# A change to a kernel

A Trainium2 kernel in raw Bass. Each change is traced through the code before it is run; then its result is given, and at the end why.

## The inputs

From the reference program:

~~~python
D_MODEL = 1024
BATCH = 1
SEQ = 1024
DEPTH = 2
DEC_BATCH = 8
DEC_SEQ = 4
PAST_LEN = 2048
PAGE_SIZE = 128
N_A_LAYERS = DEPTH // 2
N_B_LAYERS = DEPTH - N_A_LAYERS
GLA_HEADS = 4
GLA_DK = D_MODEL // (2 * GLA_HEADS)
GLA_DV = D_MODEL // GLA_HEADS
GLA_QK = GLA_HEADS * GLA_DK
GLA_VD = GLA_HEADS * GLA_DV
GLA_GATE_RANK = 16
GLA_GATE_TAU = 16.0
GLA_CHUNK = 64
GLA_SPLITS = (GLA_QK, 2 * GLA_QK, 2 * GLA_QK + GLA_VD, 2 * GLA_QK + 2 * GLA_VD)
GLA_IN = 2 * GLA_QK + 2 * GLA_VD + GLA_GATE_RANK
ATT_HEAD_DIM = 64
ATT_HEADS = D_MODEL // ATT_HEAD_DIM
ATT_KV_HEADS = max(1, ATT_HEADS // 8)
ATT_GROUP = ATT_HEADS // ATT_KV_HEADS
D_ATT = ATT_HEADS * ATT_HEAD_DIM
KV_W = ATT_KV_HEADS * ATT_HEAD_DIM
WINDOW = 128
WIN_BUF = min(WINDOW, PAST_LEN)
N_BUCKETS = 32
MAX_DISTANCE = 128
D_FF = 2816
CONV_W = 3
EPS = 1e-6
kernel_name = 'yoco_gla_swa_sink_convffn_step'
_drawn_inputs = setup_inputs
def setup_inputs(seed: int = 0) -> dict:
    key = jax.random.key(seed)
    keys = list(jax.random.split(key, 32))
    def nrm(shape, scale):
        return scale * jax.random.normal(keys.pop(), shape, jnp.float32)
    def gain(shape):
        return 1.0 + 0.05 * jax.random.normal(keys.pop(), shape, jnp.float32)
    out = {}
    out['x_prompt'] = nrm((BATCH, SEQ, D_MODEL), 1.0)
    out['x_sample'] = nrm((DEC_BATCH, DEC_SEQ, D_MODEL), 1.0)
    out['state_gla'] = nrm((N_A_LAYERS, DEC_BATCH, GLA_HEADS, GLA_DK, GLA_DV), 0.5)
    out['cache_conv'] = nrm((DEPTH, DEC_BATCH, CONV_W - 1, D_FF), 1.0)
    out['cache_k_win'] = nrm((DEC_BATCH, WIN_BUF, ATT_KV_HEADS, ATT_HEAD_DIM), 1.0)
    out['cache_v_win'] = nrm((DEC_BATCH, WIN_BUF, ATT_KV_HEADS, ATT_HEAD_DIM), 1.0)
    out['g_mix_pre'] = gain((DEPTH, D_MODEL))
    out['g_mix_post'] = gain((DEPTH, D_MODEL))
    out['g_ffn_pre'] = gain((DEPTH, D_MODEL))
    out['g_ffn_post'] = gain((DEPTH, D_MODEL))
    out['w_in_a'] = nrm((N_A_LAYERS, D_MODEL, GLA_IN), D_MODEL ** -0.5)
    out['w_gate_up'] = nrm((N_A_LAYERS, GLA_GATE_RANK, GLA_QK), GLA_GATE_RANK ** -0.5)
    out['b_gate'] = nrm((N_A_LAYERS, GLA_QK), 0.1)
    out['g_gla_out'] = gain((N_A_LAYERS, GLA_DV))
    out['w_out_a'] = nrm((N_A_LAYERS, GLA_VD, D_MODEL), GLA_VD ** -0.5)
    out['g_kv'] = gain((D_MODEL,))
    out['w_kv'] = nrm((D_MODEL, 2 * KV_W), D_MODEL ** -0.5)
    out['rel_bias'] = nrm((N_BUCKETS, ATT_HEADS), 0.5)
    out['w_q_b'] = nrm((N_B_LAYERS, D_MODEL, D_ATT), D_MODEL ** -0.5)
    out['sinks'] = nrm((N_B_LAYERS, ATT_HEADS), 0.5)
    out['w_o_b'] = nrm((N_B_LAYERS, D_ATT, D_MODEL), D_ATT ** -0.5)
    out['w_up'] = nrm((DEPTH, D_MODEL, 2 * D_FF), D_MODEL ** -0.5)
    out['conv_w'] = nrm((DEPTH, CONV_W, D_FF), CONV_W ** -0.5)
    out['conv_b'] = nrm((DEPTH, D_FF), 0.02)
    out['w_down'] = nrm((DEPTH, D_FF, D_MODEL), D_FF ** -0.5)
    return out
def setup_inputs(seed=0):
    import zlib
    import numpy as np
    out = dict(_drawn_inputs(seed))
    spreads = {}
    factors = {'sinks': 8.0, 'conv_b': 3.24}
    for name, (base, spread) in spreads.items():
        noise = np.random.default_rng([zlib.crc32(name.encode()), seed]).standard_normal(out[name].shape)
        drawn = base * np.exp(spread * noise) if base else spread * noise
        out[name] = __import__('jax').numpy.asarray(drawn.astype(out[name].dtype))
    for name, factor in factors.items():
        out[name] = (out[name] * factor).astype(out[name].dtype)
    return out
~~~

## The kernel

This version passes the check below. Parts that the changes do not touch are left out, as marked.

~~~python
import math
from contextlib import ExitStack
import numpy as np
import concourse.bass as bass
from concourse import mybir
fp32 = mybir.dt.float32
fp32r = mybir.dt.float32r
bf16 = mybir.dt.bfloat16
ALU = mybir.AluOpType
ACT = mybir.ActivationFunctionType
AX = mybir.AxisListType
P = 128
D = 1024
KT = D // P
# ... lines 15 to 26 left out
HD, NQ, NKV = 64, 16, 2
# ... lines 28 to 37 left out
RL = 383
# ... lines 39 to 51 left out
HP = 512
HB = HP // WIN
# ... lines 54 to 57 left out
KH = KT // 2
KV_TILE = 13
def weight_order():
    names, rows = [], []
# ... lines 62 to 111 left out
        X, p = divmod(q, 8)
        put(("aq", X, p), W_M1 + HW * (p // 4) + p % 4)
    def att_downs(k):
        X, d = divmod(k, 4)
# ... lines 116 to 137 left out
def build(nc, wall, xT, gains, ffnpar, wgate, state, kcT, vc, ck, cv, onehot, masks, smask, bmask,
# ... lines 139 to 141 left out
    r_dram = nc.dram_tensor("bias_scratch", [NQ * P * RL], fp32, kind="Internal").ap()
    names, rows = weight_order()
# ... lines 144 to 146 left out
    with ctx:
# ... lines 148 to 158 left out
        WX = [HALF[X][1] for X in range(2)]
        WM = WX[1]
        U_ = WM * 4
        AH = [place(f"act_hi{X}", [P, KT, WX[X]], fp32r) for X in range(2)]
        AL = [place(f"act_lo{X}", [P, KT, WX[X]], fp32r) for X in range(2)]
        ACC = [place(f"acc{X}", [P, KT, WX[X]]) for X in range(2)]
        NM_AT = at[0]
        NM = [place("normed0", [P, KH, WX[0]], offset=NM_AT), place("normed1", [P, KH, WX[1]])]
# ... lines 167 to 214 left out
        RB = place("bias_rows", [NQ, RL])
# ... lines 216 to 261 left out
        rb_full, rb_row, rb_out = sem("bias_row_full"), sem("bias_row_copied"), sem("bias_rows_out")
# ... lines 263 to 267 left out
        sq_done, ps_step, ps_done = sem("squares_done"), sem("squares_folded"), sem("squares_summed")
        ss_done, ms_done, rs_done = sem("square_sums_done"), sem("mean_squares_done"), sem("rstd_done")
        po_done, ha_done = sem("post_norm_done"), sem("residual_done")
        nm_done, ah_done, al_done = sem("pre_norm_done"), sem("act_hi_done"), sem("act_lo_done")
# ... lines 272 to 311 left out
        PASSES = [(0, 1)] + [(i, X) for i in range(1, 4) for X in range(2)] + [(4, 0)]
        NORMS = tally([(i, kind, X) for i, X in PASSES for kind in (("pre",), ("post", "pre"), ("post", "kv"), ("post", "pre"), ("post",))[i]])
        ACTS = tally([(i, kind, X) for i, X in PASSES for kind in (("pre",), ("pre",), ("kv", "mix"), ("pre",), ())[i]])
# ... lines 315 to 339 left out
        def w_load(sp, b):
            if b >= RAW:
                sp.wait_ge(w_lo, b - RAW + 1)
            sp.dma_start(WR[:, b % RAW], wall[rows[b]]).then_inc(w_in[b % RAW], 16)
        def w_round(act, b):
            if b < NW:
                act.wait_ge(w_in[b % RAW], 16 * (b // RAW) + 16)
                nc.scalar.activation(WH[:, b % RING], WR[:, b % RAW], ACT.Copy).then_inc(w_hi, 1)
# ... lines 348 to 356 left out
        def project(pe, X, b, c, bank, full, ks=range(KT)):
            o, n = CHUNKS[X][c]
            s = b % RING
            for k in ks:
                wh, wl = WH[:, s, k * P:(k + 1) * P], WL[:, s, k * P:(k + 1) * P]
                for w, a, first in ((wl, AH, True), (wh, AL, False), (wh, AH, False)):
                    last = nc.tensor.matmul(PS[:, bank, 0:n], w, a[X][:, k, o:o + n],
                                            start=(k == 0 and first), stop=(k == KT - 1 and w is wh and a is AH))
            if ks[-1] == KT - 1:
                last.then_inc(full, 1)
        FIRST, SECOND, ALL = range(0, KH), range(KH, KT), range(KT)
        def down_units(X, group=None):
# ... lines 369 to 371 left out
        def down_unit(pe, X, group, m, blocks, hi, lo, bank, free):
# ... lines 373 to 376 left out
            for t in range(2):
                s = blocks[t] % RING
                wh, wl = WH[:, s, n * P:(n + 1) * P], WL[:, s, n * P:(n + 1) * P]
                for x, (w, a) in enumerate(((wl, hi), (wh, lo), (wh, hi))):
                    last = nc.tensor.matmul(PS[:, bank, 0:w_], w, a[t][:, o:o + w_],
                                            start=(t == 0 and x == 0), stop=(t == 1 and x == 2))
            last.then_inc(dn_full, 1)
        def down_add(dve, X, group, m, bank, first):
            n, c = down_units(X, group)[m]
            o, w_ = CHUNKS[X][c]
            a = ACC[X][:, n, o:o + w_]
            dve.wait_ge(dn_full, DN[group] + m + 1)
            if first:
                nc.vector.tensor_copy(a, PS[:, bank, 0:w_]).then_inc(dn_add, 1)
            else:
# ... lines 392 to 399 stand in the diff
                act.wait_ge(dn_add, DN[LAST[i, X]] + (m + 1) * KH * len(CHUNKS[X]))
                prior = {(1, 0): (0, "pre", 1), (1, 1): (1, "pre", 0), (2, 0): (1, "pre", 1), (2, 1): (2, "mix", 0),
                         (3, 0): (2, "mix", 1), (3, 1): (3, "pre", 0), (4, 0): (3, "pre", 1)}[i, X]
                if m == 0:
                    act.wait_ge(al_done, 2 * ACTS[prior])
            elif i:
                act.wait_ge(ha_done, 4 * POSTS[i, X])
# ... lines 407 to 413 stand in the diff
            dve.wait_ge(sq_done, 2 * n - 1 + m)
            nc.vector.tensor_tensor(x[:, 0:2], x[:, 0:2], x[:, 2:4], ALU.add).then_inc(ps_step, 1)
            if m == 0:
                dve.wait_ge(ps_step, 3 * n - 2)
# ... lines 418 to 422 left out
                nc.vector.tensor_tensor(RS[X][:], RS[X][:], x[:, 0], ALU.add).then_inc(ps_done, 1)
        def pe_sum(pe, i, kind, X, bank):
            n = NORMS[i, kind, X]
            pe.wait_ge(ps_done, 2 * n)
# ... lines 427 to 436 stand in the diff
            return slice(2 * y, 2 * y + 2)
        def act_h_load(act, i, X, y):
            p = POSTS[i, X]
            if y < 2:
                act.wait_ge(ps_done, 2 * NORMS[i, "post", X])
# ... lines 442 to 445 left out
            for c, a, b, o in SEGS[X]:
                src = xT[c, :, pair(y), a:b] if i == 1 else h_dram[X][:, pair(y), o:o + b - a]
                act.dma_start(NM[X][:, pair(y % 2), o:o + b - a], src).then_inc(h_in[y % 2], 16)
        def act_h_store(act, i, X):
            act.wait_ge(ha_done, 4 * POSTS[i, X])
            act.dma_start(h_dram[X], ACC[X][:]).then_inc(h_out[X], 16)
        def dve_scale(dve, i, X, y):
            dve.wait_ge(rs_done, NORMS[i, "post", X])
            for n in (2 * y, 2 * y + 1):
                last = nc.vector.scalar_tensor_tensor(ACC[X][:, n], ACC[X][:, n], col(POST_G[i] + n), RS[X][:], ALU.mult, ALU.mult)
            last.then_inc(po_done, 1)
        def dve_residual(dve, i, X, y):
# ... lines 458 to 460 left out
            a = ACC[X][:, pair(y)]
            nc.vector.tensor_tensor(a, a, NM[X][:, pair(y % 2)], ALU.add).then_inc(ha_done, 1)
        def dve_norm(dve, i, kind, X, m, z):
            a = ACTS[i, kind, X]
            dve.wait_ge(rs_done, NORMS[i, "kv" if kind == "mix" else kind, X])
            if m:
                dve.wait_ge(al_done, 2 * a - 1)
            elif kind == "mix":
                dve.wait_ge(al_done, 2 * a - 2)
# ... lines 470 to 485 stand in the diff
                last.then_inc(al_done, 1)
# ... lines 487 to 506 stand in the diff
                dve_fold(dve, i, "post", X, k)
            elif name[0] == "s":
                dve_scale(dve, i, X, k)
            elif name[0] == "a":
                dve_residual(dve, i, X, k)
            elif name[0] == "F":
                dve_fold(dve, i, next_kind(i), X, k)
            elif name[0] == "n":
                dve_norm(dve, i, next_kind(i), X, k, "ab".index(name[2]))
            elif name[0] == "l":
                dve_lo(dve, i, next_kind(i), X, k, "ab".index(name[2]))
        def pe_step(pe, i, X, name, bank):
            if name == "sum":
                pe_sum(pe, i, "post", X, bank)
            elif name == "Sum":
                pe_sum(pe, i, next_kind(i), X, bank)
        TURNS = 2 * H
        LV = (4, 0, 1, 2, 3)
        ACT_GLA = ({("middle", 0): ("Sq0",), ("end", 0): ("Sq1",), ("start", 1): ("Root",), ("end", 1): ("hi0",), ("end", 2): ("hi1",)},
                   {("middle", 0): ("sq0",), ("end", 0): ("sq1",), ("start", 1): ("root", "h0", "h1"), ("end", 1): ("h2", "h3"),
                    ("middle", 2): ("Sq0",), ("end", 2): ("Sq1",), ("start", 3): ("Root",), ("middle", 3): ("hi0",), ("outputs", 3): ("hi1",)})
        DVE_GLA = ({("states", 0): ("F0",), ("sums", 0): ("F1",), ("states", 1): ("n0a", "n0b"), ("sums", 1): ("l0a",),
                    ("scores", 2): ("l0b",), ("states", 2): ("n1a", "n1b"), ("sums", 2): ("l1a",), ("start", 3): ("l1b",)},
                   {("states", 0): ("f0",), ("sums", 0): ("f1",), ("states", 1): ("s0", "s1", "a0", "a1"),
                    ("sums", 1): ("s2", "s3", "a2", "a3"), ("states", 2): ("F0",), ("sums", 2): ("F1",),
                    ("scores", 3): ("n0a", "n0b"), ("states", 3): ("l0a", "l0b", "n1a", "n1b"), ("squares", 3): ("l1a", "l1b")})
        PE_GLA = ({0: "Sum"}, {0: "sum", 2: "Sum"})
        SUMS_AT = {1: (0, "pre", 1), H + 1: (1, "post", 0), H + 3: (1, "pre", 0)}
# ... lines 535 to 540 left out
        def pe_gla(pe):
            pe.wait_ge(w_lo, BLK["glr", 0] + 1)
            pe.wait_ge(rb_row, 1)
# ... lines 544 to 557 left out
            def key(u, ks):
                X = u // H
                pe.wait_ge(w_lo, BLK["k", u] + 1)
                for c in range(len(CHUNKS[X])):
                    if X and ks is not SECOND:
# ... lines 563 to 575 left out
            def turn(u):
# ... lines 577 to 598 left out
                def by_token():
                    pe.wait_ge(v_ev_, VR[u, 1, len(CHUNKS[X]) - 1])
                    if u in SUMS_AT:
                        pe.wait_ge(ms_done, NORMS[SUMS_AT[u]])
# ... lines 603 to 673 left out
                if more:
                    pe.wait_ge(r_ev, VR[u, (u + 1) // H, last_c])
                    if u == H - 1:
                        pe.wait_ge(al_done, 2 * ACTS[0, "pre", 1])
# ... lines 678 to 741 left out
        def dve_gla(dve):
# ... lines 743 to 761 left out
            def distance(u, s):
# ... lines 763 to 779 left out
                nc.vector.tensor_tensor(tr, right, ref.broadcast_to(shape), ALU.subtract).then_inc(lv_d, 1)
# ... lines 781 to 792 left out
            def masked(u, s):
                X, n = u // H, LV[s]
                dve.wait_ge(lv_pe, 5 * u + s + 1)
                if s == 0:
                    if X:
                        nc.vector.tensor_tensor(AT[0:SAMP, HP:WM], PS[0:SAMP, 3, 0:SAMP], SMASK[:], ALU.mult)
                    nc.vector.tensor_tensor(AT[:, 0:HP].rearrange("p (c i) -> p c i", i=CH),
                                            PS[:, 6].rearrange("p (c i) -> p c i", i=CH),
                                            MLEV[:, n:n + 1].broadcast_to([P, HB, CH]), ALU.mult).then_inc(lv_m, 1)
# ... lines 802 to 949 left out
        def act_gla(act):
            act.wait_ge(glr_one, 1)
            def glr_copy(X, bank):
                for c, (o, w_) in enumerate(CHUNKS[X]):
                    act.wait_ge(glr_full, GLRC[X, c])
                    nc.scalar.activation(GLR[0:RANK, o:o + w_], PS[0:RANK, bank + c, 0:w_], ACT.Copy).then_inc(glr_ev, 1)
                round_after(act, ("glr", X))
            def gates(u):
                X = u // H
                act.wait_ge(g_full, AT_TURN[u, len(CHUNKS[X]) - 1])
                for c, (o, w_) in enumerate(CHUNKS[X]):
                    nc.scalar.activation(Z[:, o:o + w_], PS[:, 6 + c, 0:w_], ACT.Copy).then_inc(g_ev, 1)
# ... lines 962 to 967 left out
            def query(u):
# ... lines 969 to 971 left out
                for c, (o, w_) in enumerate(CHUNKS[X]):
                    act.wait_ge(qk_full, QK["q", u, c])
                    nc.scalar.activation(Q[:, o:o + w_], PS[:, 4 + c, 0:w_], ACT.Copy, scale=DK ** -0.5).then_inc(qk_ev, 1)
                round_after(act, ("q", u))
            def key(u):
# ... lines 977 to 979 left out
                for c, (o, w_) in enumerate(CHUNKS[X]):
                    act.wait_ge(qk_full, QK["k", u, c])
                    nc.scalar.activation(K[:, o:o + w_], PS[:, (5, 4 + c)[X], 0:w_], ACT.Copy).then_inc(qk_ev, 1)
# ... lines 983 to 993 left out
            def values(u, t):
                if u:
                    act.wait_ge(gq_l, u)
                for c, (o, w_) in enumerate(CHUNKS[u // H]):
                    act.wait_ge(v_full_, VR[u, t, c])
                    nc.scalar.activation(O[:, t, o:o + w_], PS[:, 2 * t + c, 0:w_], ACT.Copy).then_inc(v_ev_, 1)
# ... lines 1000 to 1012 left out
            def turn(u):
# ... lines 1014 to 1016 left out
                def outgate(t):
                    for c, (o, w_) in enumerate(CHUNKS[X]):
                        act.wait_ge(r_full, VR[u, t, c])
                        nc.scalar.activation(R[:, t, o:o + w_], PS[:, 4 + (c if X else t), 0:w_], ACT.Copy).then_inc(r_ev, 1)
# ... lines 1021 to 1054 left out
                if X:
                    last = nc.scalar.activation(KDS[:], PS[0:SAMP, 3, P:2 * P], ACT.Copy)
# ... lines 1057 to 1064 left out
                def kept(i):
                    act.wait_ge(o_full, 4 * u + 2 * i + 2)
                    nc.scalar.activation(O[:, :, 2 * i * CH:2 * (i + 1) * CH],
                                         PS[:, 2 + i].rearrange("p (d n) -> p d n", d=2), ACT.Copy).then_inc(o_ev, 1)
                kept(0)
                if X:
                    act.wait_ge(os_full, h + 1)
                    nc.scalar.activation(O[:, :, HP:WM], PS[:, 0:2, 0:SAMP], ACT.Copy).then_inc(os_ev, 1)
# ... lines 1073 to 1080 left out
                nc.scalar.activation(SQ0[:, :, 0:W], O[:, :, 0:W], ACT.Square).then_inc(gq_sq, 1)
# ... lines 1082 to 1097 left out
                nc.scalar.activation(OH0[:, :, 0:W], O[:, :, 0:W], ACT.Copy).then_inc(gq_h, 1)
# ... lines 1099 to 1102 left out
                for step in gla_steps(ACT_GLA, u, "end"):
# ... lines 1104 to 1110 left out
                turn(u)
            act.wait_ge(dn_full, dn_end(("gla", TURNS - 1)))
            for t in range(2):
                round_after(act, ("o", TURNS - 1, t))
# ... lines 1115 to 1123 stand in the diff
                if names[b][0] == "r" and names[b][2] == 0 and names[b][1] + 1 < TURNS:
                    u = names[b][1] + 1
                    sp.wait_ge(g_full, AT_TURN[u - 1, len(CHUNKS[(u - 1) // H]) - 1])
                    sp.dma_start(WG[:], wgate[u % H]).then_inc(wg_in, 16)
                w_load(sp, b)
                if names[b] in (("v", 0, 0), ("r", 0, 0)):
                    x_load(sp, ("v", "r").index(names[b][0]))
        FFN_I, FFN_PASS = (1, 1, 3, 3), ((1, 1), (2, 0), (3, 1), (4, 0))
        PE_FFN = {3: "sum", 9: "Sum"}
        DVE_FFN = ({1: ("f0",), 2: ("f1",), 4: ("s0", "s1"), 5: ("a1", "s2", "s3"), 6: ("a3",), 7: ("F0",), 8: ("F1",),
                    10: ("n0a", "n0b"), 11: ("l0b", "n1a"), 13: ("l1b",)},
                   {4: ("a0",), 5: ("a2",), 10: ("l0a",), 11: ("n1b",), 12: ("l1a",)})
        ACT_FFN = ({1: ("sq1",), 3: ("root",), 5: ("h3",), 6: ("Sq0",), 7: ("Sq1",), 9: ("Root",), 10: ("hi0",), 12: ("hi1",)},
                   {0: ("sq0",), 2: ("h0", "h1"), 4: ("h2",)})
        def ffn_steps(table, f, t):
            return [(*FFN_PASS[f], name) for name in table.get(t, ())
                    if f < 3 or name[0] in "fsah" and name[:2] != "hi" or name == "root"]
# ... lines 1141 to 1146 left out
        def pe_ffn_tile(pe, f, t):
            X, n = f % 2, len(CHUNKS[f % 2])
            if t == 0:
                pe.wait_ge(al_done, 2 * ACTS[FFN_I[f], "pre", X])
            pe.wait_ge(w_lo, BLK["u", f, t] + 1)
            for c in range(n):
                if t - 3 + n >= 0:
                    pe.wait_ge(u_ev, TILE[f, t - 3 + n, c])
                elif X:
# ... lines 1156 to 1161 left out
            if f == 1 and t == KV_TILE:
                pe.wait_ge(al_done, 2 * ACTS[2, "kv", 0])
# ... lines 1164 to 1174 left out
            for c in range(n):
                if t - 3 + n >= 0:
                    pe.wait_ge(h_made, TILE[f, t - 3 + n, c])
                elif X:
# ... lines 1179 to 1188 left out
        def pe_ffn(pe, l):
            for f, t in ffn_tiles(l):
# ... lines 1191 to 1195 left out
                if t in (4, 10) and (t == 4 or f < 3):
                    i, X = FFN_PASS[f]
                    pe.wait_ge(ms_done, NORMS[i, "post" if t == 4 else next_kind(i), X])
# ... lines 1199 to 1214 left out
        def dve_ffn(dve, l):
# ... lines 1216 to 1246 left out
            def product(f, t):
# ... lines 1248 to 1252 left out
                for c, (o, w_) in enumerate(CHUNKS[X]):
                    dve.wait_ge(val_full, TILE[f, t, c])
                    bank = 2 + (t % 2 if n == 1 else c)
                    end = min(o + w_, HP)
                    last = nc.vector.tensor_tensor(H_[:, o:end], C[:, o:end], PS[:, bank, 0:end - o], ALU.mult)
                    if o + w_ > HP:
                        last = nc.vector.tensor_tensor(H_[:, HP:WX[X]].rearrange("p (b s) -> p b s", s=LS), tail(C)[:, :, 0:LS],
                                                       PS[:, bank, end - o:w_].rearrange("p (b s) -> p b s", s=LS), ALU.mult)
                    last.then_inc(h_made, 1)
            for f, t in ffn_tiles(l):
# ... lines 1263 to 1283 left out
                if group is not None:
# ... lines 1285 to 1292 left out
        def act_ffn(act, l):
# ... lines 1294 to 1296 left out
            def bias(f, t):
# ... lines 1298 to 1300 left out
                for c, (o, w_) in enumerate(CHUNKS[X]):
# ... lines 1302 to 1304 left out
                    bank = t % 2 if n == 1 else c
                    end = min(o + w_, HP)
                    last = nc.scalar.activation(U[:, 2 + o:2 + end], PS[:, bank, 0:end - o], ACT.Copy)
                    if o + w_ > HP:
                        last = nc.scalar.activation(U[:, HUP:HUW].rearrange("p (b s) -> p b s", s=2 + LS)[:, :, 2:2 + LS],
                                                    PS[:, bank, end - o:w_].rearrange("p (b s) -> p b s", s=LS), ACT.Copy)
# ... lines 1311 to 1314 left out
                if X:
                    act.wait_ge(pre, FT * l + t + 1)
                if t >= 2:
                    act.wait_ge(h_made, TILE[f, t - 2, n - 1])
                elif X:
# ... lines 1320 to 1329 stand in the diff
                    for x, dst in ((0, KTT), (1, VTT)):
                        act.wait_ge(kv_full, KVF[0, x, 0])
                        nc.scalar.activation(dst[:, 0:HP], PS[:, 6 + x, 0:HP], ACT.Copy).then_inc(kv_ev, 1)
                        round_after(act, ("kv", 0, x))
                if f == 1 and t in (KV_TILE + 1, KV_TILE + 2):
                    act_hi(act, 2, "mix", 0, t - KV_TILE - 1)
# ... lines 1336 to 1340 left out
                if f == 1 and t == KV_TILE + 2:
                    act.wait_ge(kt_full, 1)
                    nc.scalar.activation(VTOK[:, 0:HB].rearrange("p a n -> p (a n)"), PS[:, 6], ACT.Copy).then_inc(kt_ev, 1)
# ... lines 1344 to 1349 left out
                if group is not None:
                    act_ffn_downs_done(act, *group)
                act.wait_ge(h_made, TILE[f, t, n - 1])
                nc.scalar.activation(HH[:, t % 2, 0:WX[X]], HF[:, t % 2, 0:WX[X]], ACT.Copy).then_inc(hh, 1)
        def pe_first_block(pe, f, what, ks):
            pe.wait_ge(al_done, 2 * ACTS[FFN_I[f], "pre", 0] - (ks[-1] < KH))
# ... lines 1356 to 1360 left out
        def act_y_store(act):
            for m in range(2):
                act.wait_ge(ha_done, 4 * POSTS[4, 0] - 2 + 2 * m)
                for c, a, b, o in SEGS[0]:
                    act.dma_start(yT[c, :, part(m), a:b], ACC[0][:, part(m), o:o + b - a]).then_inc(y_out, 16)
        NIT, PAIRS, WINDOWS = 16 * HB, 16, 8
        def it_of(g):
            q, i = divmod(g, HB)
            X = q // 8
            return X, q, i, HB * X + i, (WIN if g % (8 * HB) % HB == 0 and X == 0 else 0)
        def group(k):
# ... lines 1372 to 1388 stand in the diff
            return (2, 1) if s < NIT // 2 else (3, 0)
        def pe_att(pe):
            def query(q, ks):
                X, p = divmod(q, 8)
                if q == 0:
                    pe.wait_ge(al_done, 2 * ACTS[2, "mix", 0])
                    pe.wait_ge(u_ev, TILE[1, FT - 1, 0])
                pe.wait_ge(w_lo, BLK["aq", X, p] + 1)
                for c in range(len(CHUNKS[X])):
                    if ks[0] == 0 and q:
# ... lines 1399 to 1407 left out
                        if q >= 11 and q % 2 and c == 0:
                            pe.wait_ge(xsa, 3 * (k - 5) + 3)
                            if q >= 13:
                                pe.wait_ge(ms_done, NORMS[3, "post" if q == 13 else "pre", 0])
                    project(pe, X, BLK["aq", X, p], c, 5 + c if q else 0, q_full, ks)
            def scores(g):
                X, q, i, blk, x0 = it_of(g)
                if i == 0:
                    pe.wait_ge(q_ev, AQ[X, q % 8, len(CHUNKS[X]) - 1])
                    if g in (0, NIT // 2):
# ... lines 1418 to 1420 left out
                for e in range(2):
                    x = slice(64 * e, 64 * e + 64)
# ... lines 1423 to 1425 left out
            def transposed(g):
                X, q, i, blk, x0 = it_of(g)
                pe.wait_ge(sc, g + 1)
                if g:
                    pe.wait_ge(te, g)
                for e in range(2):
                    for k in range(x0 // WIN, 2):
                        m = 2 * e + k
                        last = nc.tensor.transpose(PS[:, 2, m * P:(m + 1) * P], EX[:, g % 3, e, k * WIN:(k + 1) * WIN],
                                                   ident[:])
                last.then_inc(tf, 1)
# ... lines 1437 to 1449 left out
            def downs(k, units):
# ... lines 1451 to 1453 left out
                if units[0] == 0:
# ... lines 1455 to 1457 left out
                    if k == 0:
                        pe.wait_ge(ms_done, NORMS[2, "kv", 1])
# ... lines 1460 to 1467 left out
            def keys_values(x, m):
                pe.wait_ge(al_done, 2 * ACTS[2, "kv", 1] - 1 + m)
# ... lines 1470 to 1486 left out
            def s_scores(d, half):
# ... lines 1488 to 1492 left out
                for e in range(2):
                    x = slice(64 * e, 64 * e + 64)
# ... lines 1495 to 1497 left out
            def s_new(d):
                pe.wait_ge(qs_ev, 2 * d + 2)
                for e in range(2):
                    x = slice(64 * e, 64 * e + 64)
# ... lines 1502 to 1504 left out
            def s_transposed(d, r):
# ... lines 1506 to 1508 left out
                elif d:
# ... lines 1510 to 1517 left out
            def s_values(d):
                pe.wait_ge(xte, 3 * d + 3)
                pe.wait_ge(vc_in, 16 * (d // 2) + 16)
                for e in range(2):
                    y = slice(64 * e, 64 * e + 64)
# ... lines 1523 to 1530 left out
            for s in range(NIT + 4):
                k, w = divmod(s, 8)
                d = k - 4
                if s < NIT:
# ... lines 1535 to 1540 stand in the diff
                elif w < 2 and k < 8:
                    query(2 * k + 1, (FIRST, SECOND)[w])
                elif w < 4 and k < 7:
                    if k == 3 and w == 2:
                        pe.wait_ge(al_done, 2 * ACTS[2, "mix", 1])
# ... lines 1546 to 1553 stand in the diff
                if d >= 0 and w == 4 and d < 4:
                    s_new(d)
                if 3 <= s < NIT + 3:
                    values(s - 3)
                if s in (20, 22):
# ... lines 1559 to 1566 left out
                if s in PE_AT:
                    if s >= 47:
                        pe.wait_ge(xsa, 3 * d + 3)
                    pe_step(pe, *pass_at(s), PE_AT[s], SUM_BANK[s])
                if s == NIT:
                    pe.wait_ge(sa, NIT)
                elif s == NIT + 2:
                    pe.wait_ge(te, NIT)
                if s >= NIT:
                    pe_first_block(pe, 2, "u" if w < 2 else "val", (FIRST, SECOND)[w % 2])
            downs(7, range(len(down_units(1))))
        def dve_att(dve):
# ... lines 1579 to 1586 left out
            def biased(g):
                X, q, i, blk, x0 = it_of(g)
                u, r = g % 2, g % 8
                if i < 2:
# ... lines 1591 to 1593 left out
                    nc.vector.tensor_copy(SS[:, u, :, 2 * WIN:NBW], SINK[:, 2 * p:2 * p + 2].unsqueeze(2)).then_inc(sk, 1)
# ... lines 1595 to 1607 left out
            def lo(g):
                X, q, i, blk, x0 = it_of(g)
                x = slice((i - 1) * WIN, (i + 1) * WIN)
# ... lines 1611 to 1619 left out
            def s_new(d):
# ... lines 1621 to 1624 left out
                nc.vector.tensor_tensor(SX[:, SEQ:T].rearrange("p (b k) -> p b k", b=NB),
                                        PS[:, 4, 2 * WIN:2 * WIN + SAMP].rearrange("p (b k) -> p b k", b=NB),
                                        SBC[:, d % 2, WIN:WIN + LS].unsqueeze(1).broadcast_to([P, NB, LS]), ALU.add).then_inc(xsa, 1)
            def s_add(d, half):
                dve.wait_ge(xsf, 2 * d + half + 1)
                nc.vector.tensor_tensor(SX[:, 512 * half:512 * half + 512].rearrange("p (b k) -> p b k", b=4),
                                        PS[:, 5].rearrange("p (b k) -> p b k", b=4),
                                        SBC[:, d % 2, 0:WIN].unsqueeze(1).broadcast_to([P, 4, WIN]), ALU.add).then_inc(xsa, 1)
# ... lines 1633 to 1699 left out
        def act_att(act):
            def query(q):
# ... lines 1702 to 1704 left out
                for c, (o, w_) in enumerate(CHUNKS[X]):
                    act.wait_ge(q_full, AQ[X, p, c])
                    if X and c:
                        if p >= 4:
                            act.wait_ge(xsf, 2 * ((p - 4) // 2) + 2)
                        nc.scalar.activation(QS[:, p % 4], PS[:, 5 + c, w_ - SAMP:w_], ACT.Copy, scale=HD ** -0.5).then_inc(qs_ev, 1)
                    nc.scalar.activation(Q1[:, q % 2, o:o + w_], PS[:, 5 + c if q else 0, 0:w_], ACT.Copy, scale=HD ** -0.5).then_inc(q_ev, 1)
# ... lines 1712 to 1730 left out
            def turned(g):
# ... lines 1732 to 1736 left out
                if x0:
                    nc.scalar.activation(PT[:, u, 1:4:2], PS[:, 2].rearrange("p (m q) -> p m q", q=P)[:, 1:4:2],
                                         ACT.Copy).then_inc(te, 1)
                else:
                    nc.scalar.activation(PT[:, u].rearrange("p m q -> p (m q)"), PS[:, 2], ACT.Copy).then_inc(te, 1)
            def hi(g):
# ... lines 1743 to 1747 left out
                nc.scalar.activation(OH1[:, q % 3, x], PS[:, 4, 0:2 * WIN], ACT.Copy).then_inc(xh, 1)
            def keys_values(x):
                for c, (o, w_) in enumerate(CHUNKS[1]):
# ... lines 1751 to 1754 left out
                    nc.scalar.activation((KTT, VTT)[x][:, o:o + w_], PS[:, 6 + c, 0:w_], ACT.Copy).then_inc(kv_ev, 1)
                round_after(act, ("kv", 1, x))
            def by_token(r):
                act.wait_ge(kt_full, 2 + r)
                if r == 0:
                    nc.scalar.activation(VTOK[:, HB:2 * HB].rearrange("p a n -> p (a n)"), PS[:, 5], ACT.Copy).then_inc(kt_ev, 1)
                else:
                    nc.scalar.activation(VTOK[0:SAMP, 8], PS[0:SAMP, 5, 0:P], ACT.Copy)
                    nc.scalar.activation(KTOK[:, 0], PS[:, 5, P:2 * P], ACT.Copy)
                    nc.scalar.activation(KTOK[0:SAMP, 1], PS[0:SAMP, 5, 2 * P:3 * P], ACT.Copy).then_inc(kt_ev, 1)
# ... lines 1765 to 1768 left out
            def s_turned(d, r):
# ... lines 1770 to 1772 left out
                if r < 2:
                    nc.scalar.activation(PX[:, 4 * r:4 * r + 4].rearrange("p b n -> p (b n)"), PS[:, 7], ACT.Copy).then_inc(xte, 1)
                else:
                    nc.scalar.activation(PXN[:], PS[0:SAMP, 7, 0:P], ACT.Copy).then_inc(xte, 1)
# ... lines 1777 to 1790 left out
            for s in range(NIT + 4):
# ... lines 1792 to 1810 left out
                if d >= 0:
                    if w == 6:
                        s_exps(d)
                    elif w < 3 and d:
                        s_turned(d - 1, w)
                    elif w == 3 and d:
                        s_hi(d - 1)
                if s in ACT_AT:
                    for name in ACT_AT[s]:
                        act_step(act, *pass_at(s), name, SUM_BANK.get(s))
                if s in (20, 23):
                    act_hi(act, 2, "mix", 1, (s - 20) // 3)
# ... lines 1823 to 1825 left out
        def sp_bias(sp, q):
            if q >= 2:
                sp.wait_ge(sa, HB * (q - 1))
            for e in range(2):
                sp.dma_start(BI[:, q % 2, e], bass.AP(r_dram.tensor, (2 * (q % 8) + e) * (P * RL) + (WIN - 1),
                                                      [[RL - 1, P], [1, 2 * WIN]])).then_inc(bi_in[q % 2], 16)
        def sp_sample_bias(sp, d):
            if d >= 2:
                sp.wait_ge(xsa, 3 * (d - 2) + 3)
            for t in range(2):
                for e in range(2):
                    y = 64 * e + 32 * t
                    sp.dma_start(SBC[y:y + 32, d % 2], bass.AP(r_dram.tensor, (4 * d + 2 * t + e) * (P * RL) + (WIN - 1),
                                                               [[0, NB], [RL - 1, LS], [1, WIN + LS]])).then_inc(sb_in[d % 2], 16)
# ... lines 1840 to 1858 left out
        def sp_value_cache(sp, n):
            if n:
                sp.wait_ge(xof, 2 * n)
            sp.dma_start(VCG[:], vc[:, :, 64 * n:64 * n + 64]).then_inc(vc_in, 16)
        def sp_rest(sp):
# ... lines 1864 to 1873 stand in the diff
                    if l:
                        sp.wait_ge(cn_out, 16)
                    sp.dma_start(PAR[:], ffnpar[l]).then_inc(fp_in, 16)
                elif name == ("u", 1, KV_TILE + 3):
                    sp_keys(sp, 0)
                elif name == ("aq", 0, 2):
# ... lines 1880 to 1882 left out
                    sp.wait_ge(rb_out, 16 * 8)
# ... lines 1884 to 1887 left out
                elif name == ("aq", 0, 5):
                    sp_bias(sp, 2)
                    sp_bias(sp, 3)
                elif name == ("ao", 0, 1, 0):
                    sp_bias(sp, 5)
                    sp_keys(sp, 1)
                elif name in BIAS_AFTER:
# ... lines 1895 to 1897 left out
                elif name == ("aq", 1, 2):
# ... lines 1899 to 1904 left out
                elif name == ("aq", 1, 5):
                    sp_sample_bias(sp, 2)
                elif name == ("ao", 1, 1, 1):
                    sp_key_cache(sp, 1)
                    sp_sample_bias(sp, 3)
                elif name == ("ao", 1, 2, 1):
# ... lines 1911 to 1915 left out
        def _(sp):
# ... lines 1917 to 1921 left out
            for y in range(4):
                for c, a, b, o in SEGS[0]:
                    sp.dma_start(ACC[0][:, pair(y), o:o + b - a], xT[c, :, pair(y), a:b]).then_inc(st_in[y], 16)
# ... lines 1925 to 1939 left out
            sp.wait_ge(rb_out, 16 * 8)
        def squares_row(y):
            return NM[1][:, y].rearrange("p (r n) -> p r n", r=2)
        def act_first_norm(act):
            act.wait_ge(one, 1)
            nc.scalar.activation(EPSC[:, 1:2], EPSC[:, 0:1], ACT.Square)
            for y in range(4):
# ... lines 1947 to 1949 left out
                nc.scalar.activation(NM[0][:, pair(y % 2)], ACC[0][:, pair(y)], ACT.Square).then_inc(e_sq, 1)
# ... lines 1951 to 1957 left out
            for y in range(4):
                act.wait_ge(e_n, y + 1)
                nc.scalar.activation(AH[0][:, pair(y)], NM[0][:, pair(y % 2)], ACT.Copy).then_inc(e_h, 1)
# ... lines 1961 to 2012 left out
        def dve_last(dve):
# ... lines 2014 to 2017 left out
            def result(c, y):
# ... lines 2019 to 2025 left out
                nc.vector.tensor_tensor(a, a, HLAST[:, pair(y), o:o + n], ALU.add).then_inc(e_h, 1)
# ... lines 2027 to 2043 left out
        def act_last(act):
# ... lines 2045 to 2047 left out
            def square(c, y):
# ... lines 2049 to 2052 left out
                nc.scalar.activation(squares_row(y), ACC[1][:, pair(y), o:o + n], ACT.Square).then_inc(e_sq, 1)
            def root(c):
# ... lines 2055 to 2060 left out
            def store(first, end, begin, stop):
                for c, a, b, o in SEGS[1]:
                    x, y = max(begin, o), min(stop, o + b - a)
                    if x < y:
                        act.dma_start(yT[c, :, first:end, a + x - o:a + y - o], ACC[1][:, first:end, x:y]).then_inc(y_out, 16)
# ... lines 2066 to 2080 left out
        def _(dve):
# ... lines 2082 to 2085 left out
            nc.vector.tensor_copy(RB[:], PS[0:NQ, 0, 0:RL]).then_inc(rb_row, 1)
# ... lines 2087 to 2103 left out
        def _(pe):
            pe.wait_ge(tb_in, 32)
            nc.tensor.matmul(PS[0:NQ, 0, 0:RL], TBL[:], OHR[:], start=True, stop=True).then_inc(rb_full, 1)
# ... lines 2107 to 2149 left out
def _lay_out(i):
# ... lines 2151 to 2182 left out
    rows = [i[n].reshape(-1, P) for n in ("g_mix_pre", "g_mix_post", "g_ffn_pre", "g_ffn_post", "g_kv", "g_gla_out")]
# ... lines 2184 to 2219 left out
~~~

## The check

Each version is built for the chip and then run in the instruction-level simulator with its race detector on. The run must end, and the outputs must be finite and agree with the reference within bounds. A version can fail by a data race, a semaphore race, a deadlock, NaN or inf, wrong values, a read of memory that it has not written, or a refusal by the build. The simulator fills memory that was never written with NaN and refuses most reads of bytes that still belong to an earlier tile.

## Change 1, to the kernel above

~~~diff
--- before.py
+++ after.py
@@ -392,8 +392,12 @@
                 nc.vector.tensor_tensor(a, a, PS[:, bank, 0:w_], ALU.add).then_inc(dn_add, 1)
         def part(m):
             return slice(m * KH, (m + 1) * KH)
-        def act_square(act, i, kind, X, m):
+        def act_square(act, i, kind, X, m, z=None):
             n = NORMS[i, kind, X]
+            if z == 1:
+                rows = slice(m * KH + 2, m * KH + 4)
+                nc.scalar.activation(NM[X][:, 2:4], ACC[X][:, rows], ACT.Square).then_inc(sq_done, 1)
+                return
             if m:
                 act.wait_ge(ps_done, 2 * n - 1)
             if kind == "post":
@@ -407,7 +411,10 @@
             else:
                 act.wait_ge(x_in[m], 32)
                 act.wait_ge(st_lo, 4)
-            nc.scalar.activation(NM[X][:], ACC[X][:, part(m)], ACT.Square).then_inc(sq_done, 1)
+            if z == 0:
+                nc.scalar.activation(NM[X][:, 0:2], ACC[X][:, m * KH:m * KH + 2], ACT.Square)
+            else:
+                nc.scalar.activation(NM[X][:], ACC[X][:, part(m)], ACT.Square).then_inc(sq_done, 1)
         def dve_fold(dve, i, kind, X, m):
             n = NORMS[i, kind, X]
             x = NM[X]
@@ -427,10 +434,12 @@
             for c, (o, w_) in enumerate(CHUNKS[X]):
                 last = nc.tensor.matmul(PS[:, bank + c, 0:w_], ones[:], RS[X][:, o:o + w_], start=True, stop=True)
             last.then_inc(ss_done, 1)
-        def act_rstd(act, i, kind, X, bank):
+        def act_log(act, i, kind, X, bank):
             n = NORMS[i, kind, X]
             act.wait_ge(ss_done, n)
             nc.scalar.activation(like(X, RS[X][:]), banks(X, bank), ACT.Ln, bias=EPSC[:, 0:1], scale=1.0 / D).then_inc(ms_done, 1)
+        def act_exp(act, i, kind, X):
+            n = NORMS[i, kind, X]
             act.wait_ge(ms_done, n)
             nc.scalar.activation(RS[X][:], RS[X][:], ACT.Exp, scale=-0.5).then_inc(rs_done, 1)
         def pair(y):
@@ -470,16 +479,16 @@
             for n in (2 * z, 2 * z + 1):
                 last = nc.vector.scalar_tensor_tensor(NM[X][:, n], ACC[X][:, m * KH + n], col(PRE_G[i, kind] + m * KH + n),
                                                       RS[X][:], ALU.mult, ALU.mult)
-            if z:
-                last.then_inc(nm_done, 1)
-        def act_hi(act, i, kind, X, m):
+            last.then_inc(nm_done, 1)
+        def act_hi(act, i, kind, X, m, pairs=(0, 1)):
             a = ACTS[i, kind, X]
             if kind == "mix":
                 act.wait_ge(kv_full, KVF[X, 1, len(CHUNKS[X]) - 1])
-            act.wait_ge(nm_done, 2 * a - 1 + m)
-            nc.scalar.activation(AH[X][:, part(m)], NM[X][:], ACT.Copy).then_inc(ah_done, 1)
+            for z in pairs:
+                act.wait_ge(nm_done, 4 * a - 3 + 2 * m + z)
+                nc.scalar.activation(AH[X][:, pair(2 * m + z)], NM[X][:, pair(z)], ACT.Copy).then_inc(ah_done, 1)
         def dve_lo(dve, i, kind, X, m, z):
-            dve.wait_ge(ah_done, 2 * ACTS[i, kind, X] - 1 + m)
+            dve.wait_ge(ah_done, 4 * ACTS[i, kind, X] - 3 + 2 * m + z)
             last = nc.vector.tensor_tensor(AL[X][:, pair(2 * m + z)], NM[X][:, pair(z)], AH[X][:, pair(2 * m + z)].bitcast(fp32),
                                            ALU.subtract)
             if z:
@@ -487,20 +496,27 @@
         def next_kind(i):
             return "kv" if i == 2 else "pre"
         def act_step(act, i, X, name, bank):
+            z = "ab".index(name[-1]) if name[-1] in "ab" else None
             if name[:2] == "sq":
-                act_square(act, i, "post", X, int(name[2]))
-            elif name == "root":
-                act_rstd(act, i, "post", X, bank)
+                act_square(act, i, "post", X, int(name[2]), z)
+            elif name[:4] == "root":
+                if name != "root_exp":
+                    act_log(act, i, "post", X, bank)
+                if name != "root_log":
+                    act_exp(act, i, "post", X)
             elif name[0] == "h" and name[1] != "i":
                 act_h_load(act, i, X, int(name[1]))
             elif name[:2] == "Sq":
-                act_square(act, i, next_kind(i), X, int(name[2]))
-                if name == "Sq0" and i:
+                act_square(act, i, next_kind(i), X, int(name[2]), z)
+                if name in ("Sq0", "Sq0a") and i:
                     act_h_store(act, i, X)
-            elif name == "Root":
-                act_rstd(act, i, next_kind(i), X, bank)
+            elif name[:4] == "Root":
+                if name != "Root_exp":
+                    act_log(act, i, next_kind(i), X, bank)
+                if name != "Root_log":
+                    act_exp(act, i, next_kind(i), X)
             elif name[:2] == "hi":
-                act_hi(act, i, next_kind(i), X, int(name[2]))
+                act_hi(act, i, next_kind(i), X, int(name[2]), (0, 1) if z is None else (z,))
         def dve_step(dve, i, X, name):
             k = int(name[1])
             if name[0] == "f":
@@ -1115,9 +1131,6 @@
         def x_load(sp, m):
             for c, a, b, o in SEGS[1]:
                 sp.dma_start(ACC[1][:, part(m), o:o + b - a], xT[c, :, part(m), a:b]).then_inc(x_in[m], 16)
-        def sp_bias_rows(sp, first, end):
-            sp.dma_start(r_dram.rearrange("(h p m) -> h p m", p=P, m=RL)[first:end],
-                         RB[first:end].unsqueeze(1).broadcast_to([end - first, P, RL])).then_inc(rb_out, 16)
         def sp_gla(sp):
             sp.dma_start(WG[:], wgate[0]).then_inc(wg_in, 16)
             for b in range(RAW, BLK["u", 0, 0]):
@@ -1320,10 +1333,16 @@
                     act.wait_ge(h_made, TILE[f - 1, FT - 2 + t, 0])
                 nc.scalar.activation(C[:, 0:cv], U[:, 2:2 + cv], ACT.Identity, bias=PAR[:, t, 19:20],
                                      scale=PAR[:, t, 18:19]).then_inc(cb, 1)
+            def bias_rows(first):
+                act.wait_ge(rb_row, 1)
+                act.dma_start(r_dram.rearrange("(h p m) -> h p m", p=P, m=RL)[first:first + 2],
+                              RB[first:first + 2].unsqueeze(1).broadcast_to([2, P, RL])).then_inc(rb_out, 16)
             for f, t in ffn_tiles(l):
                 X, n = f % 2, len(CHUNKS[f % 2])
                 cv = (HP, HUW - 2)[X]
                 bias(f, t)
+                if f == 0 and t in range(3, 19, 2):
+                    bias_rows(t - 3)
                 for step in ffn_steps(ACT_FFN[0], f, t):
                     act_step(act, *step, 6)
                 if f == 1 and t == KV_TILE:
@@ -1372,17 +1391,17 @@
             return ("att", k // 4, k % 4)
         def down_bank(k, m):
             return (3, 6, 7)[(DN[group(k)] + m) % 3]
-        ACT_AT = {0: ("sq0",), 1: ("sq1",), 2: ("h0", "h1"), 3: ("root",), 5: ("h2",), 6: ("h3",), 8: ("Sq0",), 9: ("Sq1",),
-                  11: ("Root",), 12: ("hi0",), 14: ("hi1",),
-                  38: ("sq0",), 39: ("sq1",), 41: ("h0", "h1"), 47: ("root",), 50: ("h2",), 51: ("h3",), 52: ("Sq0",), 53: ("Sq1",),
-                  55: ("Root",), 57: ("hi0",), 60: ("hi1",)}
-        DVE_AT = {1: ("f0",), 2: ("f1",), 4: ("s0", "s1"), 5: ("a0", "s2"), 6: ("a1", "s3"), 7: ("a2",), 8: ("a3",), 9: ("F0",),
+        ACT_AT = {0: ("sq0",), 1: ("sq1",), 2: ("h0", "h1"), 3: ("root_log",), 4: ("root_exp",), 5: ("h2",), 6: ("h3",),
+                  8: ("Sq0",), 9: ("Sq1",), 11: ("Root_log",), 12: ("Root_exp", "hi0a"), 13: ("hi0b",), 14: ("hi1a",), 15: ("hi1b",),
+                  38: ("sq0a",), 39: ("sq0b",), 41: ("sq1a",), 42: ("sq1b",), 44: ("h0", "h1"), 47: ("root_log",), 48: ("root_exp",),
+                  50: ("h2",), 51: ("h3",), 53: ("Sq0a",), 54: ("Sq0b",), 55: ("Sq1a",), 56: ("Sq1b",), 57: ("Root_log",),
+                  58: ("Root_exp",), 59: ("hi0a",), 60: ("hi0b",), 61: ("hi1a",), 62: ("hi1b",)}
+        DVE_AT = {1: ("f0",), 2: ("f1",), 5: ("s0", "s1", "a0"), 6: ("s2", "a1"), 7: ("s3", "a2"), 8: ("a3",), 9: ("F0",),
                   10: ("F1",), 12: ("n0a", "n0b"), 13: ("l0a", "l0b"), 14: ("n1a", "n1b"), 15: ("l1a", "l1b"),
-                  39: ("f0",), 40: ("f1",), 48: ("s0",), 49: ("s1",), 50: ("a0", "s2"), 51: ("a1", "s3"), 52: ("a2", "a3"),
-                  53: ("F0",), 54: ("F1",), 56: ("n0a",), 57: ("n0b",), 58: ("l0a", "l0b"), 59: ("n1a",), 60: ("n1b",),
-                  61: ("l1a",), 62: ("l1b",)}
-        PE_AT = {3: "sum", 11: "Sum", 47: "sum", 55: "Sum"}
-        SUM_BANK = {3: 6, 11: 6, 47: 5, 55: 5}
+                  40: ("f0",), 43: ("f1",), 49: ("s0", "a0"), 50: ("s1", "a1"), 51: ("s2", "a2"), 52: ("s3", "a3"),
+                  55: ("F0",), 57: ("F1",), 59: ("n0a", "n0b"), 60: ("l0a", "l0b"), 61: ("n1a", "n1b"), 62: ("l1a",), 63: ("l1b",)}
+        PE_AT = {3: "sum", 11: "Sum", 47: "sum", 57: "Sum"}
+        SUM_BANK = {3: 6, 11: 6, 47: 5, 57: 5}
         FIRST_QUERIES = {0: (1, range(0, 3)), 1: (1, range(3, 6)), 2: (1, range(6, 8))} | {3 + y: (2, range(2 * y, 2 * y + 2)) for y in range(4)}
         QUERY_DONE = {1: 2, 2: 6} | {q: 8 * ((q - 1) // 2) + (1 if q % 2 else 3) for q in range(3, PAIRS)}
         def pass_at(s):
@@ -1535,6 +1554,8 @@
                     scores(s)
                 if s == 0:
                     pe.wait_ge(dn_add, dn_end((1, FG - 1)))
+                if 2 <= s < NIT + 2:
+                    transposed(s - 2)
                 if k == 0:
                     if w in FIRST_QUERIES:
                         query(*FIRST_QUERIES[w])
@@ -1546,8 +1567,6 @@
                     query(2 * k + 2, (FIRST, SECOND)[w - 2])
                 if k == 2 and w < 4:
                     keys_values(w // 2, w % 2)
-                if 2 <= s < NIT + 2:
-                    transposed(s - 2)
                 if w >= 4 and 1 <= k < 8:
                     units = len(down_units((k - 1) // 4)) // 4
                     downs(k - 1, range((w - 4) * units, (w - 3) * units))
@@ -1864,10 +1883,6 @@
             for b in range(BLK["u", 0, 0], NW):
                 w_load(sp, b)
                 name = names[b]
-                if name[0:2] == ("u", 0) and name[2] in range(2, 18, 2):
-                    if name[2] == 2:
-                        sp.wait_ge(rb_row, 1)
-                    sp_bias_rows(sp, name[2] - 2, name[2])
                 if name in (("val", 0, 1), ("val", 2, 1)):
                     l = name[1] // 2
                     sp.wait_ge(dn_full, DN[2 * l, 0])
~~~

### Trace

1. The hunks in order.
   - `act_square`: a `z` argument; z==0 squares rows 0:2 of the half with no increment, z==1 squares rows 2:4 and increments `sq_done`. Touches NM[X] and ACC[X].
   - `act_rstd` is split into `act_log` (`ms_done`) and `act_exp` (`rs_done`).
   - `dve_norm` increments `nm_done` on both z. `act_hi` works per pair and increments `ah_done` per pair. `dve_lo` waits on the new count.
   - `act_step` parses the suffixes a/b and _log/_exp.
   - `sp_bias_rows` is removed. `bias_rows` on the ACT queue writes `r_dram` from RB and increments `rb_out`.
   - `ACT_AT`, `DVE_AT`, `PE_AT` and `SUM_BANK` are retimed. The second Sum goes from step 55 to step 57, bank 5.
   - `transposed(s - 2)` on PE moves ahead of the query work.
   - The SP loop loses its bias-row block and its `rb_row` wait.

2. Squares. Does `sq_done` still reach `2 * n - 1 + m`? One increment per half remains, on the z==1 instruction. z==0 carries the waits (`ps_done`, `dn_add`), and "sq0a" precedes "sq0b" at steps 38 and 39 on the same queue. The Trainium skill's PSUM page calls ScalarE a strict FIFO, and an increment on the last of several activations is also how `by_token` reports its KTOK copies. Fold f0 at 40 follows 39; sq1a at 42-1=41 waits `ps_done >= 2n-1`, set by f0 on DVE at 40. Fold f1 is at 43, after sq1b at 42. `act_h_load` waits `ps_done` at 2n before overwriting NM. The counts agree.

3. Pair counts. With a=1, `nm_done` goes 1,2,3,4 for (m,z) = (0,0),(0,1),(1,0),(1,1), and `4 * a - 3 + 2 * m + z` gives the same 1..4. For a=2 it gives 5..8. "hi0" with no suffix has `name[-1]` equal to "0", so z is None and both pairs run; "hi0a" gives pair 0. Does NM get overwritten by n1a while hi0b still reads it? `dve_norm` with m=1 waits `al_done >= 2a-1`, which l0b raises after waiting `ah_done >= 4a-2`, that is, after hi0b. Closed. The calls `act_hi(act, 2, "mix", ...)` use the default pairs and add two increments each, so 4 per activation holds.

4. Suffix parsing. "root" ends in "t", "root_log" in "g", "root_exp" in "p", so z stays None; "root" runs both halves, "root_log" only the log, "root_exp" only the exp. "h0" still reaches `act_h_load`, and "Sq0a" still triggers `act_h_store`. Nothing lost here.

5. Bias rows. `range(3, 19, 2)` gives t = 3,5,...,17, eight trips, `first` = 0,2,...,14, so all 16 heads and `rb_out` = 128, which equals `16 * 8`. The wait `act.wait_ge(rb_row, 1)` replaces the SP one. RB is written by the DVE copy that raises `rb_row`. SP's wait on `rb_out` stands at block ("aq", 0, 2), well after the f=0 tiles whose weights ACT needs. DMA issue from ACT is legal HWDGE by the Trainium skill's DMA page. Whether RB's bytes are shared with a later buffer depends on left-out placements.

6. Moved transpose. At step s it waits `sc >= s-1` and `te >= s-2`, both from earlier steps of ACT. Bank 2 is not one that the printed query code uses. The order within ACT's step is left out, so only the printed waits can be judged; none points from `sc` of step s-2 to a query of step s.

7. Retimed sums, first half. PE Sum stays at 11, ACT logs at 11 and exps at 12, DVE norms at 12. The post sum stays at 3, log at 3, exp at 4, and DVE scales at 5 wait on `rs_done`. `downs` at k==0 waits `ms_done` for (2,"kv",1); `downs(0, ...)` runs at k=1, s=12 onward, after the Sum at 11. In order.

8. Retimed sums, second half. PE's `query` has its own waits on `ms_done`:
   `if q >= 11 and q % 2 and c == 0:` ... `if q >= 13: pe.wait_ge(ms_done, NORMS[3, "post" if q == 13 else "pre", 0])`.
   Which steps run these? `elif w < 2 and k < 8: query(2 * k + 1, (FIRST, SECOND)[w])`. For q=13, k=6, w=0, s=48; the post sum is at PE step 47 and its log at ACT step 47. That one is satisfied before.
   For q=15, k=7, w=0, s=56. It waits for NORMS[3, "pre", 0].

9. Who raises that count? Only `act_log` for (3, "pre", 0), which ACT meets as "Root_log" at step 57. It first does `act.wait_ge(ss_done, n)`, and `ss_done` for that n comes from `pe_sum`, called through `PE_AT[57] = "Sum"`. PE's stream is in program order: step 56's query precedes step 57's `pe_step`. Before the change the Sum sat at 55, one step ahead of the wait at 56; now it sits after it.

10. Could an earlier increment satisfy the wait? Each `act_log` increments `ms_done` once, and n counts the norms in order. PASSES places (3, 0) with "post" then "pre", so NORMS[3,"pre",0] is one above NORMS[3,"post",0]. `pass_at(s)` gives (3, 0) for every s >= 32, so between ACT steps 47 and 57 no other log runs. At PE step 56 the count is at most NORMS[3,"post",0], one short.

11. Could the wait be skipped? The line stands inside the loop over c, under a block opened by `if ks[0] == 0 and q:`; at s=56 ks is FIRST, so ks[0] is 0, q is 15, odd, and c is 0 on the first trip. Left-out lines lie between that header and the wait, but the indentation keeps it in such a block, and `"post" if q == 13 else "pre"` only has a "pre" use at q=15. So PE waits for ACT's log, ACT's log waits for PE's Sum, and PE's Sum is queued behind the wait.

12. Weighing. The cycle PE (56) → ACT `ms_done` (57) → PE `ss_done` (57) holds on every schedule. DVE's F1 at 57 does not break it, since PE never reaches the Sum. The bank 5 order between query 15 and the moved Sum would only matter past this point. The counts of the other hunks close, so the forecast is a deadlock in the attention phase.

Verdict before the run: it deadlocks (chance of passing: 3 in 100).

### Result

The version deadlocked.

~~~text
DeadlockException: Deadlock detected!
simulate(): machine quiescent with 31 timeline(s) still parked — deadlock:
  core 0 I-21494: parked on SemWait { wait: SyncWait { sync_type: semaphore, id: 133, ant_name: Some("mean_squares_done"), wait_mode: sem_ge_imm, wait_value: Some(11), wait_reg: None }, receive_overhead_ns: 29 }
  core 0 I-27333: parked on SemWait { wait: SyncWait { sync_type: semaphore, id: 96, ant_name: Some("barrier_Pool_Activation_PE_DVE_SP_gather"), wait_mode: sem_ge_imm, wait_value: Some(4), wait_reg: None }, receive_overhead_ns: 8 }
  core 0 I-4796: parked on SemWait { wait: SyncWait { sync_type: semaphore, id: 237, ant_name: Some("att_hi"), wait_mode: sem_ge_imm, wait_value: Some(27), wait_reg: None }, receive_overhead_ns: 7 }
~~~

## Trying a fix

Steps 8 to 11 hold: `mean_squares_done` 11 is NORMS[3, "pre", 0], awaited at PE step 56. Sum must precede it. Step 57 would also ask xsa 12, though `s_new(3)` comes at 60. The other message lines are likely consequences. Retiming squares, folds, Sum and Root together cures both.

~~~diff
--- before.py
+++ after.py
@@ -1395,12 +1395,12 @@
                   8: ("Sq0",), 9: ("Sq1",), 11: ("Root_log",), 12: ("Root_exp", "hi0a"), 13: ("hi0b",), 14: ("hi1a",), 15: ("hi1b",),
                   38: ("sq0a",), 39: ("sq0b",), 41: ("sq1a",), 42: ("sq1b",), 44: ("h0", "h1"), 47: ("root_log",), 48: ("root_exp",),
-                  50: ("h2",), 51: ("h3",), 53: ("Sq0a",), 54: ("Sq0b",), 55: ("Sq1a",), 56: ("Sq1b",), 57: ("Root_log",),
-                  58: ("Root_exp",), 59: ("hi0a",), 60: ("hi0b",), 61: ("hi1a",), 62: ("hi1b",)}
+                  50: ("h2",), 51: ("h3",), 52: ("Sq0a", "Sq0b"), 53: ("Sq1a", "Sq1b"), 55: ("Root_log",),
+                  56: ("Root_exp",), 59: ("hi0a",), 60: ("hi0b",), 61: ("hi1a",), 62: ("hi1b",)}
         DVE_AT = {1: ("f0",), 2: ("f1",), 5: ("s0", "s1", "a0"), 6: ("s2", "a1"), 7: ("s3", "a2"), 8: ("a3",), 9: ("F0",),
                   10: ("F1",), 12: ("n0a", "n0b"), 13: ("l0a", "l0b"), 14: ("n1a", "n1b"), 15: ("l1a", "l1b"),
                   40: ("f0",), 43: ("f1",), 49: ("s0", "a0"), 50: ("s1", "a1"), 51: ("s2", "a2"), 52: ("s3", "a3"),
-                  55: ("F0",), 57: ("F1",), 59: ("n0a", "n0b"), 60: ("l0a", "l0b"), 61: ("n1a", "n1b"), 62: ("l1a",), 63: ("l1b",)}
-        PE_AT = {3: "sum", 11: "Sum", 47: "sum", 57: "Sum"}
-        SUM_BANK = {3: 6, 11: 6, 47: 5, 57: 5}
+                  53: ("F0",), 54: ("F1",), 59: ("n0a", "n0b"), 60: ("l0a", "l0b"), 61: ("n1a", "n1b"), 62: ("l1a",), 63: ("l1b",)}
+        PE_AT = {3: "sum", 11: "Sum", 47: "sum", 55: "Sum"}
+        SUM_BANK = {3: 6, 11: 6, 47: 5, 55: 5}
         FIRST_QUERIES = {0: (1, range(0, 3)), 1: (1, range(3, 6)), 2: (1, range(6, 8))} | {3 + y: (2, range(2 * y, 2 * y + 2)) for y in range(4)}
         QUERY_DONE = {1: 2, 2: 6} | {q: 8 * ((q - 1) // 2) + (1 if q % 2 else 3) for q in range(3, PAIRS)}
~~~

Squares at 52 and 53, folds at 53 and 54, Sum and log at 55 precede the query at 56, as in the passing kernel, and xsa then needs only 9. The split squares, split root and pairwise high parts stay. The remaining risk is a cycle in the retimed norm and high steps from 59 to 63, which the deadlock hid; the matching first-half steps already ran, so passing is likely. Chance of passing: 85 in 100.

The patched version passed the check.

The run confirms that with the Sum at 55 the wait at step 56 is met and steps 59 to 63 form no cycle; the patched version was not run on a chip. The patch cures the fault. It gives up part of the change: in the second half `Sq0a` and `Sq0b` share step 52, and `Sq1a` and `Sq1b` share 53. The second half's `F0`, `F1` and Sum are also back at their old steps. No run reached the xsa wait at 57; that it could not be met rests partly on left-out lines. No other printed place needs mending.

## Why change 1 failed

The code decides this case. A wait cannot be met if its only increment depends on work queued later on the waiting engine. Before the change `55: "Sum"` and `55: ("Root",)` put the sum and its log ahead of the query at step 56, and only that placing protected it.

A chip would hang too (not run): the Trainium skill's page on debugging hangs lists an unsatisfiable set of semaphore waits as a cause.

The trace in hindsight. The forecast was right, and steps 8 to 11 decided it.

Steps 5, 6 and 11 rested partly on left-out lines: RB's placement and the branch holding SP's `rb_out` wait, the order inside ACT's step, and the lines between `if ks[0] == 0 and q:` and the wait. The result settles step 11's doubt. The patched version keeps the bias-row and transpose changes, which answers steps 5 and 6 for the simulator only. The trace did not weigh the `xsa` wait that `if s >= 47:` puts before the moved Sum.

To carry over. When a retiming table moves an instruction to a later step, list the hard-coded waits on the semaphores it leads to, and check that no wait that needs its count now comes before it on its own queue. Recount also any wait before it whose value is computed from the step.
